# A change to a kernel

A Trainium2 kernel in Tile. Each change is traced through the code before it is run; then its result is given, and at the end why.

## The inputs

From the reference program:

~~~python
D_MODEL = 1024
BATCH = 1
SEQ = 2048
DEPTH = 1
EPS = 1e-6
CONV_WIDTH = 4
MIX_WIDTH = 2 * D_MODEL
ATT_HEAD_DIM = 64
ATT_WIDTH = MIX_WIDTH // 4
ATT_HEADS = ATT_WIDTH // ATT_HEAD_DIM
Q_BLOCK = 128
SSD_HEAD_DIM = 64
SSD_WIDTH = MIX_WIDTH // 2
SSD_HEADS = SSD_WIDTH // SSD_HEAD_DIM
SSD_GROUPS = 2
SSD_STATE = 128
SSD_CHUNK = 128
SSD_CONV_DIM = SSD_WIDTH + 2 * SSD_GROUPS * SSD_STATE
DT_MIN = 0.001
DT_MAX = 0.1
LRU_WIDTH = MIX_WIDTH // 4
LRU_BLOCKS = 8
LRU_BLOCK_DIM = LRU_WIDTH // LRU_BLOCKS
LRU_C = 8.0
IN_SIZES = (ATT_WIDTH, ATT_WIDTH, ATT_WIDTH, ATT_WIDTH, ATT_HEADS,
            SSD_WIDTH, SSD_CONV_DIM, SSD_HEADS,
            LRU_WIDTH, LRU_WIDTH)
D_IN = sum(IN_SIZES)
kernel_name = 'hymba_fox_ssd_rglru_hybrid'
_drawn_inputs = setup_inputs
def setup_inputs(seed: int = 0) -> dict:
    key = jax.random.key(seed)
    ks = jax.random.split(key, 24)
    f32 = jnp.float32
    L = DEPTH
    nrm = lambda k, s: jax.random.normal(k, s, f32)
    x = nrm(ks[0], (BATCH, SEQ, D_MODEL))
    norm_g = 1.0 + 0.05 * nrm(ks[1], (L, D_MODEL))
    w_in = nrm(ks[2], (L, D_MODEL, D_IN)) * D_MODEL ** -0.5
    q_norm_g = 1.0 + 0.05 * nrm(ks[3], (L, ATT_HEAD_DIM))
    k_norm_g = 1.0 + 0.05 * nrm(ks[4], (L, ATT_HEAD_DIM))
    forget_b = jax.random.uniform(ks[5], (L, ATT_HEADS), f32, minval=1.0, maxval=4.0)
    ssd_conv_w = nrm(ks[6], (L, CONV_WIDTH, SSD_CONV_DIM)) * CONV_WIDTH ** -0.5
    ssd_conv_b = 0.02 * nrm(ks[7], (L, SSD_CONV_DIM))
    dt0 = jnp.exp(jax.random.uniform(ks[8], (L, SSD_HEADS), f32) * (math.log(DT_MAX) - math.log(DT_MIN)) + math.log(DT_MIN))
    ssd_dt_bias = dt0 + jnp.log(-jnp.expm1(-dt0))
    ssd_a_log = jnp.log(jax.random.uniform(ks[9], (L, SSD_HEADS), f32, minval=1.0, maxval=16.0))
    ssd_d = 1.0 + 0.1 * nrm(ks[10], (L, SSD_HEADS))
    ssd_norm_g = 1.0 + 0.05 * nrm(ks[11], (L, SSD_WIDTH))
    lru_conv_w = nrm(ks[12], (L, CONV_WIDTH, LRU_WIDTH)) * CONV_WIDTH ** -0.5
    lru_conv_b = 0.02 * nrm(ks[13], (L, LRU_WIDTH))
    lru_w_a = nrm(ks[14], (L, LRU_BLOCKS, LRU_BLOCK_DIM, LRU_BLOCK_DIM)) * LRU_BLOCK_DIM ** -0.5
    lru_b_a = 0.02 * nrm(ks[15], (L, LRU_WIDTH))
    lru_w_x = nrm(ks[16], (L, LRU_BLOCKS, LRU_BLOCK_DIM, LRU_BLOCK_DIM)) * LRU_BLOCK_DIM ** -0.5
    lru_b_x = 0.02 * nrm(ks[17], (L, LRU_WIDTH))
    a_pow_c = jax.random.uniform(ks[18], (L, LRU_WIDTH), f32, minval=0.9, maxval=0.999)
    s = a_pow_c ** (1.0 / LRU_C)
    lru_lambda = jnp.log(s) - jnp.log1p(-s)
    w_out = nrm(ks[19], (L, MIX_WIDTH, D_MODEL)) * MIX_WIDTH ** -0.5
    return {'x': x, 'norm_g': norm_g, 'w_in': w_in, 'q_norm_g': q_norm_g, 'k_norm_g': k_norm_g,
            'forget_b': forget_b, 'ssd_conv_w': ssd_conv_w, 'ssd_conv_b': ssd_conv_b,
            'ssd_dt_bias': ssd_dt_bias, 'ssd_a_log': ssd_a_log, 'ssd_d': ssd_d,
            'ssd_norm_g': ssd_norm_g, 'lru_conv_w': lru_conv_w, 'lru_conv_b': lru_conv_b,
            'lru_w_a': lru_w_a, 'lru_b_a': lru_b_a, 'lru_w_x': lru_w_x, 'lru_b_x': lru_b_x,
            'lru_lambda': lru_lambda, 'w_out': w_out}
def setup_inputs(seed=0):
    import zlib
    import numpy as np
    out = dict(_drawn_inputs(seed))
    spreads = {}
    factors = {'q_norm_g': 8.0, 'k_norm_g': 8.0, 'ssd_conv_b': 3.497, 'lru_b_a': 64.0, 'lru_b_x': 52.417}
    for name, (base, spread) in spreads.items():
        noise = np.random.default_rng([zlib.crc32(name.encode()), seed]).standard_normal(out[name].shape)
        drawn = base * np.exp(spread * noise) if base else spread * noise
        out[name] = jnp.asarray(drawn.astype(out[name].dtype))
    for name, factor in factors.items():
        out[name] = (out[name] * factor).astype(out[name].dtype)
    return out
~~~

## The kernel

This version passes the check below. Parts that the changes do not touch are left out, as marked.

~~~python
from contextlib import ExitStack
import concourse.bass as bass
import concourse.tile as tile
from concourse import mybir
from concourse.masks import make_identity
from concourse._compat import with_exitstack
F32 = mybir.dt.float32
F32R = mybir.dt.float32r
I32 = mybir.dt.int32
BF16 = mybir.dt.bfloat16
AF = mybir.ActivationFunctionType
ALU = mybir.AluOpType
AX = mybir.AxisListType
PSUM = bass.MemoryType.PSUM
DRAM = bass.MemoryType.DRAM
P = 128
S = 2048
D = 1024
NT = S // P
KD = D // P
EPS = 1e-6
C_Q, C_K, C_V, C_ZA, C_F, C_ZS, C_X, C_DT, C_XL, C_ZL = (
    0, 512, 1024, 1536, 2048, 2056, 3080, 4616, 4632, 5144)
NEG = -1.0e30
NSL = 8
NQ = 4
QB = 5
FIRST = 12
RATE = 290
LEAD = 3
ZPOOL = True
LORD = "x0 x1 z0 g0 x2 z1 g1 x3 z2 z3 g2 g3"
LAG = 4
HP = 700
AHEAD = 1
AVL = 3
LT = 3
END = 14
MORE = 2
NDV = 3
UP, DOWN = (0, 1, 2, 3, 4, 5, 6, 7), (7, 6, 5, 4, 3, 2, 1, 0)
ORD = (DOWN,) + (UP,) * 6 + (DOWN,)
XB = 7
PB = (2, 3, 2, 1)
@with_exitstack
def hybrid_block(ctx, tc, x, norm_g, w_in, q_norm_g, k_norm_g, forget_b, ssd_conv_w, ssd_conv_b,
# ... lines 47 to 49 left out
    def tpool(**kw):
        if kw.get("space") is not DRAM:
            kw["reuse_waits"] = "tile"
        return tc.tile_pool(**kw)
    V, A, G, T = nc.vector, nc.scalar, nc.gpsimd, nc.tensor
    dma = nc.sync.dma_start
# ... lines 56 to 61 left out
    def dram(name, shape, dt=F32):
        return dp.tile(shape, dt, name=name, tag=name)
# ... lines 64 to 76 left out
    gt_d = [dram(f"gt_d{g}", [4, P, S]) for g in range(2)]
    at_d = dram("at_d", [4, P, S])
    lr_d = [dram(f"lr_d{m}", [P, S]) for m in range(4)]
    def ctile(name, shape, dt=F32):
        return cp.tile(shape, dt, name=name, tag=name)
    ident = ctile("ident", [P, P])
# ... lines 83 to 85 left out
    tri = ctile("tri", [P, P])
    G.affine_select(out=tri, in_=ones, pattern=[[1, P]], compare_op=ALU.is_ge, fill=0.0,
                    base=0, channel_multiplier=-1)
    drow = ctile("drow", [P, 16])
    G.dma_start(drow, ssd_d[0:1, :].partition_broadcast(P))
    NV = 102
# ... lines 92 to 95 left out
    CV = {}
    dt = ctile("dt", [P, NT, 16])
    etot = ctile("etot", [P, NT, 16])
    rsn = ctile("rsn", [P, NT, 2])
    lsp = ctile("lsp", [P, 4])
    nlsp = ctile("nlsp", [P, 4])
    def rsqrt(pool, y, v, n, tag):
        i1 = pool.tile([P, n], I32, name=f"{tag}_i", tag="rs_i")
        t = pool.tile([P, n], F32, name=f"{tag}_t", tag="rs_t")
        V.tensor_scalar(i1, v.bitcast(I32), 1, None, op0=ALU.logical_shift_right)
        V.tensor_scalar(y.bitcast(I32), i1, -1.0, float(0x5F3759DF), op0=ALU.mult, op1=ALU.add)
        for _ in range(3):
            V.tensor_tensor(t, y, v, op=ALU.mult)
            V.scalar_tensor_tensor(t, t, -0.5, y, op0=ALU.mult, op1=ALU.mult)
            V.scalar_tensor_tensor(y, t, 1.5, y, op0=ALU.add, op1=ALU.mult)
    def rsqrt1(pool, y, v, scale, tag):
        t = pool.tile([P, 1], F32, name=f"{tag}_t", tag="rs_t1")
        h = pool.tile([P, 1], F32, name=f"{tag}_h", tag="rs_h1")
        A.activation(t, v, AF.Sqrt, scale=scale, bias=eps)
        V.tensor_scalar(h, v, 0.5 * scale, 0.5 * EPS, op0=ALU.mult, op1=ALU.add)
        V.reciprocal(y, t)
        V.scalar_tensor_tensor(t, y, h, y, op0=ALU.mult, op1=ALU.mult)
        V.scalar_tensor_tensor(y, t, -1.5, y, op0=ALU.add, op1=ALU.mult)
    def softplus(pool, y, xin, shape, tag):
        def tmp(nm):
            return pool.tile(shape, F32, name=f"{tag}_{nm}", tag=f"sp_{nm}")
# ... lines 122 to 124 left out
        V.tensor_scalar(d, e, 1.0, None, op0=ALU.add)
        V.reciprocal(d, d)
        V.tensor_scalar(e, e, -1.0, 1.0, op0=ALU.mult, op1=ALU.add)
        V.tensor_tensor(e, e, d, op=ALU.mult)
        for _ in range(3):
            V.tensor_tensor(e, e, e, op=ALU.mult)
        V.tensor_scalar(d, e, 2.0, None, op0=ALU.add)
        V.reciprocal(d, d)
        V.tensor_tensor(e, e, d, op=ALU.mult)
        V.tensor_tensor(z2, e, e, op=ALU.mult)
# ... lines 135 to 137 left out
        V.scalar_tensor_tensor(p, p, 1.0, e, op0=ALU.add, op1=ALU.mult)
        V.tensor_scalar(ax, xin, 0.0, None, op0=ALU.max)
        V.scalar_tensor_tensor(y, p, 2.0, ax, op0=ALU.mult, op1=ALU.add)
# ... lines 141 to 143 left out
    psY = pb.enter_context(tpool(name="psY", bufs=3, space=PSUM))
# ... lines 145 to 149 left out
    for tb in range(4):
        up = upa if tb < 2 else upb
        uh.append([up.tile([P, 512], F32R, name=f"uh{tb}_{k}", tag=f"uh{tb}_{k}")
                   for k in range(KD)])
        ul.append([up.tile([P, 512], F32R, name=f"ul{tb}_{k}", tag=f"ul{tb}_{k}")
                   for k in range(KD)])
    gcount = [0]
    def weights(cols, rawp=wrp, eng=(V,)):
        n = sum(w for _, w in cols)
        i = gcount[0]
        gcount[0] += 1
        wh, wl = [], []
        for k in range(KD):
            raw = rawp.tile([P, n], F32, name=f"wr{i}_{k}", tag="wr")
            h = wp.tile([P, n], F32R, name=f"wh{i}_{k}", tag="wh")
            l = wp.tile([P, n], F32R, name=f"wl{i}_{k}", tag="wl")
            o = 0
            for c, w in cols:
                dma(raw[:, o:o + w], w_in[k * P:(k + 1) * P, c:c + w])
                o += w
            A.copy(h, raw)
            eng[k % len(eng)].tensor_tensor(l, raw, h.bitcast(F32), op=ALU.subtract)
            wh.append(h)
            wl.append(l)
        return wh, wl, n
    sgx = ExitStack()
    sg = sgx.enter_context(tpool(name="sg", bufs=1, side="right"))
    nacs, eacs, dec = (sg.tile([P, NT, 16], F32, name=nm) for nm in ("nacs", "eacs", "dec"))
# ... lines 178 to 181 left out
    with tpool(name="p0", bufs=2) as p0, tpool(name="p01", bufs=1) as p01, \
            tpool(name="px", bufs=XB) as px:
        xts = {}
        def load_x(t):
            xts[t] = px.tile([P, D], F32, name=f"xt{t}", tag="xt")
            dma(xts[t], xf[t * P:(t + 1) * P, :])
        ngr = p01.tile([8, P], F32, name="ngr")
# ... lines 189 to 194 left out
        pr = psY.tile([P, P], F32, name="pr", tag="Y")
        T.transpose(pr[:, 0:8], ngr, ident[0:8, 0:8])
        V.tensor_copy(ngc, pr[:, 0:8])
        rows = p01.tile([P, P], F32, name="rows")
        V.memset(rows, 0.0)
        r = 0
        def put(name, src, n):
            nonlocal r
            dma(rows[r:r + n, :], src)
            CV[name] = r
            r += n
# ... lines 206 to 221 left out
        def c1(name, i=0):
            j = CV[name] + i
            return cv[:, j:j + 1]
        dg = cvp.tile([P, 4, P], F32, name="dg", tag="stx")
        A.activation(p01.tile([P, 1], F32, name="tab"), eps, AF.Sqrt)
        def norm_x(tb):
            ss = p0.tile([P, 4], F32, name=f"ss{tb}", tag="ss")
            rs = p0.tile([P, 4], F32, name=f"rs{tb}", tag="rs")
            for i in range(4):
                t = tb * 4 + i
                if tb == 0 and i % 2:
                    sq = cv3.tile([P, D], BF16, name=f"sq{t}", tag="acc")
                    V.tensor_tensor_reduce(sq, xts[t], xts[t], 1.0, 0.0, ALU.mult, ALU.add,
                                           ss[:, i:i + 1])
                else:
                    sq = p01.tile([P, D], BF16, name=f"sq{t}", tag="sq")
# ... lines 238 to 255 left out
        for tb in range(4):
            if tb + AHEAD < 4:
                norm_x(tb + AHEAD)
            for k in range(KD):
                pt, tag = ((psY, "Y"), (pst, "pt"))[(tb * KD + k) % 5 % 2]
                pt = pt.tile([P, 512], F32, name=f"pu{tb}_{k}", tag=tag)
# ... lines 262 to 271 left out
            if tb == 0:
                pr = psY.tile([P, P], F32, name="pr2", tag="Y")
# ... lines 274 to 283 left out
    def proj_tok(w, t, name):
        wh, wl, n = w
        ps = psj.tile([P, 512], F32, name=name, tag="pj")
        h, l, sl = uh[t // 4], ul[t // 4], slice(t % 4 * P, t % 4 * P + P)
        for k in range(KD):
            T.matmul(ps[:, 0:n], h[k][:, sl], wh[k], start=(k == 0), stop=False)
            T.matmul(ps[:, 0:n], h[k][:, sl], wl[k], start=False, stop=False)
            T.matmul(ps[:, 0:n], l[k][:, sl], wh[k], start=False, stop=(k == KD - 1))
        return ps
    def proj_tok2(w, t2, name, space=None):
        wh, wl, n = w
        pp, tag = space or (psj, "pj")
        ps = pp.tile([P, 2, 256], F32, name=name, tag=tag)
        for k in range(KD):
            for i in range(2):
# ... lines 299 to 301 left out
                T.matmul(ps[:, i, :], h[k][:, sl], wh[k], start=(k == 0 and i == 0), stop=False,
                         skip_group_check=True)
                T.matmul(ps[:, i, :], h[k][:, sl], wl[k], start=False, stop=False,
                         skip_group_check=True)
                ins = T.matmul(ps[:, i, :], l[k][:, sl], wh[k], start=False, stop=last,
                               skip_group_check=True)
        anchor[0] = ins
        return ps
    anchor = [None, None]
    def proj_ch(w, m, tb, name):
        wh, wl, n = w
        ps = psj.tile([P, 512], F32, name=name, tag="pj")
        ms = slice(m * P, m * P + P)
        for k in range(KD):
            T.matmul(ps, wh[k][:, ms], uh[tb][k], start=(k == 0), stop=False)
            T.matmul(ps, wh[k][:, ms], ul[tb][k], start=False, stop=False)
            ins = T.matmul(ps, wl[k][:, ms], uh[tb][k], start=False, stop=(k == KD - 1))
        anchor[0] = ins
        return ps
    def group_v(vpool, g):
        cols = [(C_V + g * 256, 256)]
        if g == 0:
            cols += [(C_F, 8), (C_DT, 16)]
        w = weights(cols)
        for t2 in range(8):
            if g == 0:
                pss = [proj_tok(w, t2 * 2 + i, f"pv{g}_{t2 * 2 + i}") for i in range(2)]
            else:
                ps = proj_tok2(w, t2, f"pv{g}_{t2}")
                pss = [ps[:, i, :] for i in range(2)]
            for i, ps in enumerate(pss):
                t = t2 * 2 + i
                vs = vpool.tile([P, 4, P], F32R, name=f"vs{g}_{t}", tag="qk")
                pv = ps[:, 0:256].rearrange("p (h d) -> p h d", d=64)
                A.activation(vs[:, :, 64:128], pv, AF.Copy, scale=0.5)
                V.scalar_tensor_tensor(vs[:, :, 0:64], pv, 0.5, vs[:, :, 64:128].bitcast(F32),
                                       op0=ALU.mult, op1=ALU.subtract)
                if g == 0:
                    V.tensor_copy(etot[:, t, 0:8], ps[:, 256:264])
                    V.tensor_copy(dt[:, t, :], ps[:, 264:280])
                dma(v_d[t * P:(t + 1) * P, g * 4:g * 4 + 4, :], vs.bitcast(F32))
    def group_za(pool, vpool, g):
        w = weights([(C_ZA + g * 256, 256)])
        pend = []
        for tb in range(4):
            for mm in range(2):
                m = g * 2 + mm
                ps = proj_ch(w, mm, tb, f"pza{m}_{tb}")
                if g == 1 and tb == 2 and mm == 0:
                    anchor[1] = anchor[0]
                th = pool.tile([P, 512], F32, name=f"th{m}_{tb}", tag="sqq")
                A.activation(th, ps, AF.Tanh, scale=0.5)
                zt = vpool.tile([P, 512], F32, name=f"zt{m}_{tb}", tag="qk")
                V.scalar_tensor_tensor(zt, th, 1.0, ps, op0=ALU.add, op1=ALU.mult)
                for f in pend:
                    f()
                pend = [lambda zt=zt, m=m, tb=tb: dma(za_d[m][:, tb * 512:(tb + 1) * 512], zt)]
        for f in pend:
            f()
    def conv(pool, ps, prev, wname, bname, m, nm, ntile, acc, tag=""):
        rt = pool.tile([P, 515], F32, name=f"rt{nm}", tag="rt" + tag)
# ... lines 363 to 373 left out
    def gates(g1):
        dtb = g1.tile([P, 16], F32, name="dtb")
        alg = g1.tile([P, 16], F32, name="alg")
        fgb = g1.tile([P, 8], F32, name="fgb")
# ... lines 378 to 380 left out
        xd = g1.tile([P, NT, 16], F32, name="xd")
        V.tensor_tensor(xd, dt, dtb.unsqueeze(1).broadcast_to([P, NT, 16]),
                        op=ALU.add)
        fx = g1.tile([P, NT, 8], F32, name="fx")
# ... lines 385 to 390 left out
        adt2 = g1.tile([P, 256], F32, name="adt")
        adt = adt2.rearrange("p (a b) -> p a b", b=16)
        V.tensor_tensor(adt, dt, alg.unsqueeze(1).broadcast_to([P, NT, 16]), op=ALU.mult)
        acs2 = g1.tile([P, 256], F32, name="acs")
        pa = psY.tile([P, 512], F32, name="pacs", tag="Y")
# ... lines 396 to 399 left out
        pa = psY.tile([P, 512], F32, name="ptot", tag="Y")
# ... lines 401 to 406 left out
        V.tensor_tensor(dec, dec, dt, op=ALU.mult)
        ar = g1.tile([P, 2, P], F32, name="ar")
        for h in range(2):
            pq = psY.tile([P, 512], F32, name=f"par{h}", tag="Y")
# ... lines 411 to 415 left out
        lf = g1.tile([P, P], F32, name="lf")
        softplus(g1, lf, fx2, [P, P], "spf")
        V.tensor_scalar(lf, lf, -1.0, None, op0=ALU.mult)
        pc = psY.tile([P, 512], F32, name="pc", tag="Y")
        T.matmul(pc[:, 0:P], tri, lf, start=True, stop=True)
        cc = g1.tile([P, NT, 8], F32, name="cc")
        V.tensor_copy(cc.rearrange("p a b -> p (a b)"), pc[:, 0:P])
        pc = psY.tile([P, 512], F32, name="pc2", tag="Y")
        T.matmul(pc[:, 0:P], ones, lf, start=True, stop=True)
        tt = g1.tile([P, NT, 8], F32, name="tt")
# ... lines 426 to 430 left out
        pq = psY.tile([P, 512], F32, name="pct", tag="Y")
        T.transpose(pq[:, 0:P], cc.rearrange("p a b -> p (a b)"), ident)
        cr = g1.tile([P, P], F32, name="cr")
        V.tensor_copy(cr, pq[:, 0:P])
        ch = g1.tile([P, P], F32R, name="ch")
        cl = g1.tile([P, P], F32R, name="cl")
        V.tensor_copy(ch, cr)
        V.tensor_tensor(cl, cr, ch.bitcast(F32), op=ALU.subtract)
# ... lines 439 to 443 left out
    with tpool(name="cl", bufs=1) as cl, tpool(name="g1", bufs=1, side="right") as g1:
        for gq in range(6):
# ... lines 446 to 449 left out
            if gq == 3:
                ll = cl.tile([P, 4], F32, name="ll")
# ... lines 452 to 458 left out
            for tb in range(4):
                for mm in range(2):
# ... lines 461 to 463 left out
                    acc = cv3.tile([P, 512], F32, name=f"acc{nm}", tag="acc")
# ... lines 465 to 471 left out
                    if m < 10:
                        pt = pst.tile([P, 4, P], F32, name=f"ptx{nm}", tag="pt")
                        for i in range(4):
                            T.transpose(pt[:, i, :], acc[:, i * P:(i + 1) * P], ident)
                        st = cvp.tile([P, 4, P], F32, name=f"st{nm}", tag="stx")
# ... lines 477 to 486 left out
    def group_zs(gq):
        w = weights([(C_ZS + gq * 256, 256)], eng=(G, V))
        for t2 in range(8):
            ps = proj_tok2(w, t2, f"pzs{gq}_{t2}")
            zt = zp.tile([P, 2, 256], F32, name=f"zs{gq}_{t2}", tag="zs")
            A.activation(zt, ps, AF.Tanh, scale=0.5)
            V.scalar_tensor_tensor(zt, zt, 1.0, ps, op0=ALU.add, op1=ALU.mult)
            dst = zs_d[gq // 2][t2 * 256:(t2 + 1) * 256, (gq % 2) * 256:(gq % 2 + 1) * 256]
            dma(dst.rearrange("(i p) c -> p i c", p=P), zt)
    with tpool(name="lxs", bufs=2) as lxs, tpool(name="lp1", bufs=1) as lp1, tpool(name="lp", bufs=2) as pool:
        wbd = {}
        HB = 1024
        for m in range(4):
            w = weights([(C_XL + m * P, P), (C_ZL + m * P, P)], eng=(G, V))
            prev = [None]
            for nm, src in (("a", lru_w_a), ("x", lru_w_x)):
                wh = lp1.tile([P, P], F32R, name=f"bdh{nm}{m}", tag=f"bdh{nm}")
                wl = lp1.tile([P, P], F32R, name=f"bdl{nm}{m}", tag=f"bdl{nm}")
                wt = lp1.tile([P, P], F32, name=f"bd{nm}{m}", tag="bd")
# ... lines 506 to 513 left out
            def part(tb):
                return tb // 2, slice(tb % 2 * 512, tb % 2 * 512 + 512), f"l{m}_{tb}"
            def stage_x(tb):
                hb, sl, nm = part(tb)
                if tb % 2 == 0:
                    XC[hb] = pool.tile([P, HB], F32, name=f"XC{m}_{hb}", tag="XC")
                ps = proj_ch(w, 0, tb, f"pl{nm}")
                prev[0] = conv(pool, ps, prev[0], "lw", "lb", m, nm, 4, XC[hb][:, sl])
                xh = lxs.tile([P, 512], F32R, name=f"xh{nm}", tag="xh")
                xl = lxs.tile([P, 512], F32R, name=f"xl{nm}", tag="xl")
                A.copy(xh, XC[hb][:, sl])
                G.tensor_tensor(xl, XC[hb][:, sl], xh.bitcast(F32), op=ALU.subtract)
                xp[tb] = xh, xl
            def stage_z(tb):
                hb, sl, nm = part(tb)
                if tb % 2 == 0:
                    ZZ[hb] = lp1.tile([P, HB], F32, name=f"ZZ{m}_{hb}", tag="ZZ")
                pz = proj_ch(w, 1, tb, f"pz{nm}")
                t3 = pool.tile([P, 512], F32, name=f"tz{nm}", tag="t1")
# ... lines 533 to 540 left out
            def stage_g(tb):
                hb, sl, nm = part(tb)
                if tb % 2 == 0:
                    RA[hb] = pool.tile([P, HB], F32, name=f"RA{m}_{hb}", tag="RA")
                    MM[hb] = lp1.tile([P, HB], F32, name=f"MM{m}_{hb}", tag="MM")
                xc, ra, mm, zz = XC[hb], RA[hb], MM[hb], ZZ[hb]
                xh, xl = xp.pop(tb)
                def gate(k):
                    wh, wl = wbd[k, m]
                    pg = pst.tile([P, 512], F32, name=f"pg{k}{nm}", tag="pt")
                    T.matmul(pg, wh, xh, start=True, stop=False)
                    T.matmul(pg, wl, xh, start=False, stop=False)
                    T.matmul(pg, wh, xl, start=False, stop=True)
                    return pg
# ... lines 555 to 559 left out
                t1 = pool.tile([P, 512], F32, name=f"ti{nm}", tag="t1")
                A.activation(t1, pg, AF.Tanh, scale=0.5, bias=c1("bx", m))
                V.scalar_tensor_tensor(xc[:, sl], t1, 1.0, xc[:, sl], op0=ALU.add, op1=ALU.mult)
                t2 = pool.tile([P, 512], F32, name=f"tt{nm}", tag="t1")
# ... lines 564 to 575 left out
                hcol[0] = lp1.tile([P, 1], F32, name=f"hc{m}_{hb}", tag="hc")
# ... lines 577 to 583 left out
    group_zs(3)
    zpx.close()
    sx = ExitStack()
    s1 = sx.enter_context(tpool(name="s1", bufs=1, side="right"))
    s2 = sx.enter_context(tpool(name="s2", bufs=2, side="right"))
    state = [None, None]
    def ssd_unit(c, g):
        u = f"{c}_{g}"
        tsl = slice(c * P, (c + 1) * P)
        hs = slice(g * 8, g * 8 + 8)
        xs = s2.tile([P, 8, 64], F32, name=f"xs{u}", tag="xs")
        zz = s1.tile([P, 512], F32, name=f"zz{u}", tag="zz")
        bm = s2.tile([P, P], F32, name=f"bm{u}", tag="bm")
        bt = s2.tile([P, P], F32, name=f"bt{u}", tag="bt")
        ct = s2.tile([P, P], F32, name=f"ct{u}", tag="ct")
# ... lines 599 to 603 left out
        pc = psY.tile([P, 512], F32, name=f"cb{u}", tag="Y")
        T.matmul(pc[:, 0:P], bt, ct, start=True, stop=True)
        xd = s1.tile([P, 8, 64], F32, name=f"xd{u}", tag="xd")
        G.tensor_tensor(xd, xs, dt[:, c, hs].unsqueeze(2).broadcast_to([P, 8, 64]), op=ALU.mult)
        if c < NT - 1:
            xe = s1.tile([P, 8, 64], F32, name=f"xe{u}", tag="xe")
            G.tensor_tensor(xe, xs, dec[:, c, hs].unsqueeze(2).broadcast_to([P, 8, 64]),
                            op=ALU.mult)
        py = psY.tile([P, 512], F32, name=f"py{u}", tag="Y")
        for q in range(2):
            qs = slice(g * 8 + q * 4, g * 8 + q * 4 + 4)
            ab = s2.tile([P, 4, P], F32, name=f"ab{u}_{q}", tag="ab")
            dma(ab.rearrange("p h l -> p (h l)"),
                acs_d[c:c + 1, qs, :].rearrange("c h l -> c (h l)").partition_broadcast(P))
            G.affine_select(out=ab, in_=ab, pattern=[[0, 4], [1, P]], compare_op=ALU.is_ge,
                            fill=NEG, base=0, channel_multiplier=-1)
            for e in range(4):
                i = g * 8 + q * 4 + e
                A.activation(ab[:, e, :], ab[:, e, :], AF.Exp, bias=nacs[:, c, i:i + 1])
            V.tensor_tensor(ab, ab, pc[:, 0:P].unsqueeze(1).broadcast_to([P, 4, P]),
                            op=ALU.mult)
            for e in range(4):
                o = (q * 4 + e) * 64
                T.matmul(py[:, o:o + 64], ab[:, e, :], xd[:, q * 4 + e, :], start=True, stop=True)
        y = s2.tile([P, 8, 64], F32, name=f"y{u}", tag="y")
        y2 = y.rearrange("p h d -> p (h d)")
        G.tensor_tensor(xs, xs, drow[:, hs].unsqueeze(2).broadcast_to([P, 8, 64]), op=ALU.mult)
        V.tensor_tensor(y2, py, xs.rearrange("p h d -> p (h d)"), op=ALU.add)
        if state[g] is not None:
            po = psY.tile([P, 512], F32, name=f"po{u}", tag="Y")
            T.matmul(po, ct, state[g].rearrange("p h d -> p (h d)"), start=True, stop=True)
            yo = s1.tile([P, 8, 64], F32, name=f"yo{u}", tag="yo")
            V.tensor_tensor(yo, po.rearrange("p (h d) -> p h d", d=64),
                            eacs[:, c, hs].unsqueeze(2).broadcast_to([P, 8, 64]), op=ALU.mult)
            V.tensor_tensor(y, y, yo, op=ALU.add)
        V.tensor_tensor(y2, y2, zz, op=ALU.mult)
        sq = s1.tile([P, 512], F32, name=f"sqy{u}", tag="yo")
        A.activation(sq, y2, AF.Square, accum_out=rsn[:, c, g:g + 1])
        if c < NT - 1:
            pn = psY.tile([P, 512], F32, name=f"pn{u}", tag="Y")
            T.matmul(pn, bm, xe.rearrange("p h d -> p (h d)"), start=True, stop=True)
            if state[g] is None:
                st = s1.tile([P, 8, 64], F32, name=f"st{u}", tag=f"st{g}")
                V.tensor_copy(st.rearrange("p h d -> p (h d)"), pn)
            else:
                st = state[g]
                G.tensor_tensor(st, st, etot[:, c, hs].unsqueeze(2).broadcast_to([P, 8, 64]),
                                op=ALU.mult)
                V.tensor_tensor(st.rearrange("p h d -> p (h d)"), st.rearrange("p h d -> p (h d)"),
                                pn, op=ALU.add)
            state[g] = st
        def store():
            pt = psY.tile([P, 4, P], F32, name=f"pty{u}", tag="Y")
            for i in range(4):
                T.transpose(pt[:, i, :], y2[:, i * P:(i + 1) * P], ident)
            yt = s1.tile([P, 4, P], F32, name=f"yt{u}", tag="yt")
            A.copy(yt, pt)
            dma(gt_d[g][:, :, tsl].rearrange("i p t -> p i t"), yt)
        return store
    store = None
    for c in range(NT):
        for g in range(2):
            nxt = ssd_unit(c, g)
            if store is not None:
                store()
            store = nxt
    store()
    rs2 = rsn.rearrange("p a b -> p (a b)")
    V.tensor_scalar(rs2, rs2, 1.0 / 512.0, 4.0 * EPS, op0=ALU.mult, op1=ALU.add)
    rsv = s1.tile([P, NT * 2], F32, name="rsv")
    V.tensor_copy(rsv, rs2)
    rsqrt(s2, rs2, rsv, NT * 2, "rg")
    sx.close()
    sgx.close()
    cx = ExitStack()
    kc = cx.enter_context(tpool(name="kc", bufs=1, side="right"))
    kvA = cx.enter_context(tpool(name="kvA", bufs=1, side="right"))
    units = [(h, sb) for h in range(8) for sb in ORD[h]]
    zm = kc.tile([P, 640], F32, name="zm")
    G.memset(zm, 0.0)
    G.affine_select(out=zm[:, 512:640], in_=zm[:, 512:640], pattern=[[-1, P]],
                    compare_op=ALU.is_ge, fill=-NEG, base=0, channel_multiplier=1)
    onr = kc.tile([P, 65], F32R, name="onr")
    G.memset(onr[:, 0:64].bitcast(F32), 0.0)
    G.memset(onr[:, 64:65].bitcast(F32), 1.0)
    idr = kc.tile([P, P], F32R, name="idr")
    V.tensor_copy(idr, ident)
    zmt = kc.tile([P, P], F32R, name="zmt")
    V.tensor_scalar(zmt, tri, NEG, -NEG, op0=ALU.mult, op1=ALU.add)
    q3s, qxs = [], []
    def make_q(pool):
        i = len(q3s)
        q3 = pool.tile([P, 512], F32R, name=f"q3{i}")
        G.memset(q3[64:128, :].bitcast(F32), 0.0)
        G.memset(q3[64:66, :].bitcast(F32), 1.0)
        q3s.append(q3)
        qxs.append(pool.tile([P, 512], F32R, name=f"qx{i}"))
    for i in range(2):
        make_q(kc)
    k2s = {}
    def make_k2(b):
        k2 = (kvB if b else kvA).tile([P, S], F32R, name=f"k2{b}")
        G.memset(k2[64:128, :].bitcast(F32), 0.0)
        G.memset(k2[96:97, :].bitcast(F32), -1.0)
        k2s[b] = k2
    make_k2(0)
    heads = {}
    qs_ = {}
    def load_head(h):
        p, b = divmod(h, 2)
        hs = slice(b * 64, b * 64 + 64)
        pool = kvB if b else kvA
        k2 = k2s[b]
        kx = pool.tile([P, S], F32R, name=f"kx{h}", tag="kx")
        vv = pool.tile([P, NT, 130], F32R, name=f"vv{h}", tag="vv")
        dma(k2[0:64, :].bitcast(F32), qk_d["k", "h", p][hs, :])
        dma(k2[64:66, :].bitcast(F32), c_d[h].rearrange("i t l -> i (t l)"))
        dma(kx[0:64, :].bitcast(F32), qk_d["k", "l", p][hs, :])
        dma(kx[64:128, :].bitcast(F32), qk_d["k", "h", p][hs, :])
        dma(vv[:, :, 0:128].bitcast(F32), v_d[:, h, :].rearrange("(t p) c -> p t c", p=P))
        G.memset(vv[:, :, 128:130].bitcast(F32), 1.0)
        heads[h] = k2, kx, vv
    def load_q(j):
        h, sb = units[j]
        p, b = divmod(h, 2)
        hs = slice(b * 64, b * 64 + 64)
        q3, qx = q3s[j // 2 % 3], qxs[j // 2 % 3]
        sb -= sb % 2
        qs = slice(sb * 256, sb * 256 + 512)
        dma(q3[0:64, :].bitcast(F32), qk_d["q", "h", p][hs, qs])
        dma(qx[0:64, :].bitcast(F32), qk_d["q", "h", p][hs, qs])
        dma(qx[64:128, :].bitcast(F32), qk_d["q", "l", p][hs, qs])
        qs_[j // 2] = q3, qx
    def load_wo(ws, k0, half, last, behind=()):
        pl = [(k0 + i, n) for i in range(4) for n in range(2)]
        tags = [f"u{p}{half}_{k}" for k in range(KD) for p in "hl"]
        raw = {}
        def load(j):
            k, n = pl[j]
            if j + 1 < len(pl):
                raw[j] = [upa.tile([P, 512], F32, name=f"wor{k}_{n}", tag=tags[2 * j + 3])]
            else:
                raw[j] = last(f"wor{k}_{n}")
            m = 512 // len(raw[j])
            for i, r in enumerate(raw[j]):
                put = dma(r, w_out[k * P:(k + 1) * P, n * 512 + i * m:n * 512 + (i + 1) * m])
                if behind:
                    tc.add_manual_dep(put.ins, behind[-1].ins.name, mybir.DependencyInfo(
                        mybir.DependencyClass.NoSync, mybir.DependencyReason.DATA))
        load(0)
        yield
        for j, (k, n) in enumerate(pl):
            if j + 1 < len(pl):
                load(j + 1)
            h = upa.tile([P, 512], F32R, name=f"woh{k}_{n}", tag=tags[2 * j])
            l = upa.tile([P, 512], F32R, name=f"wol{k}_{n}", tag=tags[2 * j + 1])
            m = 512 // len(raw[j])
            for i, r in enumerate(raw[j]):
                hc, lc = h[:, i * m:(i + 1) * m], l[:, i * m:(i + 1) * m]
                if 4 <= k < 12:
                    g = c1("sg", k - 4)
                    A.activation(hc, r, AF.Copy, scale=g)
                    V.scalar_tensor_tensor(lc, r, g, hc.bitcast(F32), op0=ALU.mult,
                                           op1=ALU.subtract)
                else:
                    A.copy(hc, r)
                    V.tensor_tensor(lc, r, hc.bitcast(F32), op=ALU.subtract)
            ws[k, n] = (h, l)
            yield
    with tpool(name="ap", bufs=2) as pool, tpool(name="ap1", bufs=1) as ap1, \
            tpool(name="qkp", bufs=QB) as qkp:
        for p in range(4):
            w = weights([(C_Q + p * P, P), (C_K + p * P, P)])
            for th in range(8 // NQ):
                ss = pool.tile([P, NQ, 8], F32, name=f"sqk{p}_{th}", tag="sqk")
                rs = pool.tile([P, NQ, 8], F32, name=f"rqk{p}_{th}", tag="rqk")
                qks = []
                for i in range(NQ):
                    t2 = th * NQ + i
                    qk = qkp.tile([P, 2, 256], F32, name=f"qk{p}_{t2}", tag="qk")
# ... lines 784 to 786 left out
                    sq = ap1.tile([P, 2, 256], F32, name=f"sq{p}_{t2}", tag="sqq")
# ... lines 788 to 793 left out
                for i, qk in enumerate(qks):
# ... lines 795 to 798 left out
                    pt = pst.tile([P, 2, 256], F32, name=f"ptq{p}_{t2}", tag="pt")
# ... lines 800 to 804 left out
                    for j, (wn, gn) in enumerate((("q", "qg"), ("k", "kg"))):
                        sh = pool.tile([P, 256], F32R, name=f"sth{p}_{t2}_{j}", tag="sth")
                        sl = pool.tile([P, 256], F32R, name=f"stl{p}_{t2}_{j}", tag="stl")
# ... lines 808 to 816 left out
            if p == 2:
                load_head(0)
                load_q(0)
    ws = [{}, {}, {}, {}]
    for _ in load_wo(ws[0], 12, 0, lambda nm: [
            wrp.tile([P, 256], F32, name=f"{nm}_{i}", tag="wr") for i in range(2)]):
        pass
    pb.close()
    pcx = ExitStack()
    o2 = cx.enter_context(tpool(name="o2", bufs=2))
# ... lines 827 to 833 left out
    kvB = cx.enter_context(tpool(name="kvB", bufs=1))
# ... lines 835 to 840 left out
    mzs = [a1.tile([P, 97], F32, name=f"mz{i}") for i in range(4)]
    for mz in mzs:
        G.memset(mz, 0.0)
    U = [{} for _ in units]
    marks = {"P": [], "A": [], "V": []}
    def maxima(j):
# ... lines 847 to 849 left out
        def first():
            if j % 2 and j + 1 < len(units):
                load_q(j + 1)
            za = a5.tile([64, 256], F32, name=f"za{j}", tag="za")
            u["za"] = za
            p, b = divmod(h, 2)
            dma(za, za_d[p][b * 64:b * 64 + 64, sb * 256:(sb + 1) * 256])
            if j % 8 == 4 and h < 7:
                load_head(h + 1)
        def chunk(i, c0):
# ... lines 860 to 866 left out
            if c0 == 0 and nc_ > 1:
                u["mc"] = a2.tile([P, 4], F32, name=f"mc{j}_{i}", tag="mc")
            ps = psS.tile([P, 512], F32, name=f"S{j}_{i}_{c0}", tag="S")
            T.matmul(ps[:, 0:w], q3[0:96, o:o + P], k2[0:96, c0:c0 + w], start=True, stop=True)
            to = col if nc_ == 1 else u["mc"][:, c0 // 512:c0 // 512 + 1]
            if c0 + w == n:
                jk = a1.tile([P, 512], BF16, name=f"jk{j}_{i}", tag="jk")
# ... lines 874 to 884 left out
    def flip(j, pm):
        h, sb = units[j]
        q3 = qs_[j // 2][0]
        o = (sb % 2) * 256
        T.transpose(pm[0:97, :], mzs[j % 4], ident)
        A.copy(q3[96:97, o:o + P], pm[64:65, :])
        A.copy(q3[96:97, o + P:o + 256], pm[96:97, :])
    def score(j, kp):
        h, sb = units[j]
        u = U[j]
        k2, kx, vv = heads[h]
        q3, qx = qs_[j // 2]
        o = (sb % 2) * 256
        last = kp == sb
        n = 384 if last else 512
        pt = psT.tile([P, 512], F32, name=f"T{j}_{kp}", tag="T")
# ... lines 901 to 912 left out
        ph = a5.tile([P, 512], F32R, name=f"ph{j}_{kp}", tag="ph")
        pl = a5.tile([P, 512], F32R, name=f"pl{j}_{kp}", tag="pl")
        marks["A"].append(A.activation(ph[:, 0:n], pt[:, 0:n], AF.Exp, scale=-1.0))
        A.activation(pt[:, 0:n], pt[:, 0:n], AF.Exp, scale=-1.0)
        marks["V"].append(V.tensor_tensor(pl[:, 0:n], pt[:, 0:n], ph[:, 0:n].bitcast(F32),
                                          op=ALU.subtract))
        u[kp] = ph, pl
        e = ph.bitcast(F32)
        if not last:
            if kp == 0:
                u["acc"] = e
            elif kp == 1:
                acc = a2.tile([P, 512], F32, name=f"ac{j}", tag="ac")
# ... lines 926 to 930 left out
        w = a2.tile([P, 256], F32, name=f"w{j}", tag="w")
# ... lines 932 to 937 left out
        u["ah"] = a2.tile([P, 256], F32R, name=f"ah{j}", tag="ah")
        u["al"] = a2.tile([P, 256], F32R, name=f"al{j}", tag="al")
# ... lines 940 to 942 left out
    def av(j, kp):
# ... lines 944 to 946 left out
        if kp == 0:
            u["O"] = psO.tile([P, 512], F32, name=f"O{j}", tag="O")
# ... lines 949 to 959 left out
    def finish(j):
# ... lines 961 to 965 left out
        to = a2.tile([64, 256], F32, name=f"to{j}", tag="to")
        su = a3.tile([1, 256], F32, name=f"su{j}", tag="su")
# ... lines 968 to 975 left out
        def store():
            dma(at_d[p][b * 64:b * 64 + 64, cs], u["za"])
            dma(s_d[qt, h:h + 1, :].rearrange("i o t -> o i t"),
                su.rearrange("o (i t) -> o i t", i=2))
            if h < 7:
                return
            sr = a1.tile([16, P], F32, name=f"sr{j}", tag="sr")
            dma(sr, s_d[qt].rearrange("i h t -> (i h) t"))
            V.reciprocal(sr, sr)
            dma(r_d[qt].rearrange("i h t -> (i h) t"), sr)
            later(lambda: ready.add(sb), 4)
# ... lines 987 to 989 left out
    def mix(t, k0, kind):
        tsl = slice(t * P, (t + 1) * P)
        mh = o2.tile([P, 4, P], F32R, name=f"mh{t}_{k0}", tag="mh")
        ml = o2.tile([P, 4, P], F32R, name=f"ml{t}_{k0}", tag="ml")
        mt = o2.tile([P, 4, P], F32, name=f"mt{t}_{k0}", tag="mt")
        if kind == "att":
            dma(mt, at_d[:, :, tsl].rearrange("i p t -> p i t"))
            rb = o4.tile([P, 4, P], F32, name=f"rb{t}", tag="xr")
# ... lines 998 to 1010 left out
        G.tensor_tensor(ml, mt, mh.bitcast(F32), op=ALU.subtract)
        return mh, ml
    def half(t, n, i, parts, xr):
        k0, kind = SEQ[i]
        mh, ml = parts
        ps = pso["P"].tile([P, 512], F32, name=f"po{t}_{n}_{k0}", tag="P")
# ... lines 1017 to 1028 left out
    SEQ = ((12, "lru"), (8, 1), (4, 0), (0, "att"))
# ... lines 1030 to 1032 left out
    def later(f, n=2):
        if clock[0] is None:
            f()
        else:
            late.append((clock[0] + n, f))
    def run_late(t):
        clock[0] = t
        while late and (t is None or late[0][0] <= t):
            late.pop(0)[1]()
    def wo_last(nm):
        return [o4.tile([P, 512], F32, name=nm, tag="xr")]
    loads = []
    def sweeps():
        for i in range(2):
            more = load_wo(ws[i + 1], SEQ[i + 1][0], 1 - i, wo_last, loads)
            xrs = {}
            def load_xr(j):
                t, n = divmod(j, 2)
                if t < NT:
                    xrs[j] = o4.tile([P, 512], F32, name=f"xr{t}_{n}_{i}", tag="xr")
                    loads.append(dma(xrs[j], (pt_d if i else xf)[
                        t * P:(t + 1) * P, n * 512:n * 512 + 512]))
            load_xr(0)
            cur = mix(0, *SEQ[i])
            for t in range(NT):
                nxt = mix(t + 1, *SEQ[i]) if t + 1 < NT else None
                for n in range(2):
                    load_xr(t * 2 + n + 1)
                    xr = xrs.pop(t * 2 + n)
                    yield from half(t, n, i, cur, xr)
                    def store(xr=xr, t=t, n=n):
                        dma(pt_d[t * P:(t + 1) * P, n * 512:n * 512 + 512], xr)
                    if t < NT - 1:
# ... lines 1066 to 1074 left out
        xs = {}
# ... lines 1076 to 1082 left out
        for w, (t, i) in enumerate(work):
            tsl = slice(t * P, (t + 1) * P)
            if i == 2:
                xs[t] = o3.tile([P, D], F32, name=f"xo{t}", tag="xo")
# ... lines 1087 to 1105 left out
    with tc.high_priority(offset=HP), tc.issue_after(anchor[1].ins):
# ... lines 1107 to 1111 left out
        flip(0, psS.tile([P, P], F32, name="pm0", tag="S"))
    count = [0, FIRST]
    def fill(ins):
        count[0] += 1
        marks["P"].append(ins)
        want = FIRST + count[0] * RATE // 288 + MORE * max(0, count[0] - 288 + END)
        while want > count[1]:
            with ExitStack() as behind:
                for m in marks.values():
                    behind.enter_context(tc.issue_after(m[max(0, len(m) - 1 - LAG)].ins))
                if next(filler):
                    break
            count[1] += 1
    tasks = [(j, kp) for j, (h, sb) in enumerate(units) for kp in range(sb + 1)]
    begin = [tasks.index((j, 0)) for j in range(len(units))]
# ... lines 1127 to 1133 left out
        ins = None
# ... lines 1135 to 1151 left out
    for _ in filler:
        pass
    cx.close()
_INS = ['x', 'norm_g', 'w_in', 'q_norm_g', 'k_norm_g', 'forget_b', 'ssd_conv_w', 'ssd_conv_b',
        'ssd_dt_bias', 'ssd_a_log', 'ssd_d', 'ssd_norm_g', 'lru_conv_w', 'lru_conv_b', 'lru_w_a',
        'lru_b_a', 'lru_w_x', 'lru_b_x', 'lru_lambda', 'w_out']
_OUTS = [((1, 2048, 1024), 'float32')]
def kernel(**inputs):
# ... lines 1160 to 1166 left out
    for name in _INS:
        a = _np.ascontiguousarray(inputs[name])
        arrays[f"in_{name}_dram"] = a
        args.append(nc.dram_tensor(f"in_{name}_dram", a.shape, _mybir.dt.from_np(a.dtype), kind="ExternalInput").ap())
    for i, (shape, dtype) in enumerate(_OUTS):
        dt = _mybir.dt.from_np(_np.dtype(dtype))
        args.append(nc.dram_tensor(f"out_{i}_dram", shape, dt, kind="ExternalOutput").ap())
# ... lines 1174 to 1179 left out
~~~

## The check

Each version is built for the chip and then run in the instruction-level simulator with its race detector on. The run must end, and the outputs must be finite and agree with the reference within bounds. A version can fail by a data race, a semaphore race, a deadlock, NaN or inf, wrong values, a read of memory that it has not written, or a refusal by the build. The simulator fills memory that was never written with NaN and refuses most reads of bytes that still belong to an earlier tile. Tile gives a tile its slot at its first write; tiles of one tag take their slots in the order in which the code first writes them, while other ready work may be reordered; a deadlock over slots is found when the kernel is built.

## Change 1, to the kernel above

~~~diff
--- before.py
+++ after.py
@@ -41,6 +41,7 @@
 UP, DOWN = (0, 1, 2, 3, 4, 5, 6, 7), (7, 6, 5, 4, 3, 2, 1, 0)
 ORD = (DOWN,) + (UP,) * 6 + (DOWN,)
 XB = 7
+SPAN = 184
 PB = (2, 3, 2, 1)
 @with_exitstack
 def hybrid_block(ctx, tc, x, norm_g, w_in, q_norm_g, k_norm_g, forget_b, ssd_conv_w, ssd_conv_b,
@@ -153,11 +154,21 @@
                    for k in range(KD)])
         ul.append([up.tile([P, 512], F32R, name=f"ul{tb}_{k}", tag=f"ul{tb}_{k}")
                    for k in range(KD)])
+    anchor = [None, None]
+    between = [None]
+    def tick(ins):
+        if between[0] is not None:
+            between[0](ins)
     gcount = [0]
     def weights(cols, rawp=wrp, eng=(V,)):
         n = sum(w for _, w in cols)
         i = gcount[0]
         gcount[0] += 1
+        if between[0] is not None:
+            with tc.high_priority(offset=HP):
+                return split_weights(cols, rawp, eng, i, n)
+        return split_weights(cols, rawp, eng, i, n)
+    def split_weights(cols, rawp, eng, i, n):
         wh, wl = [], []
         for k in range(KD):
             raw = rawp.tile([P, n], F32, name=f"wr{i}_{k}", tag="wr")
@@ -305,9 +316,10 @@
                          skip_group_check=True)
                 ins = T.matmul(ps[:, i, :], l[k][:, sl], wh[k], start=False, stop=last,
                                skip_group_check=True)
+            if k % 2:
+                tick(ins)
         anchor[0] = ins
         return ps
-    anchor = [None, None]
     def proj_ch(w, m, tb, name):
         wh, wl, n = w
         ps = psj.tile([P, 512], F32, name=name, tag="pj")
@@ -316,6 +328,8 @@
             T.matmul(ps, wh[k][:, ms], uh[tb][k], start=(k == 0), stop=False)
             T.matmul(ps, wh[k][:, ms], ul[tb][k], start=False, stop=False)
             ins = T.matmul(ps, wl[k][:, ms], uh[tb][k], start=False, stop=(k == KD - 1))
+            if k % 2:
+                tick(ins)
         anchor[0] = ins
         return ps
     def group_v(vpool, g):
@@ -586,8 +600,9 @@
     sx = ExitStack()
     s1 = sx.enter_context(tpool(name="s1", bufs=1, side="right"))
     s2 = sx.enter_context(tpool(name="s2", bufs=2, side="right"))
+    s4 = sx.enter_context(tpool(name="s4", bufs=4, side="right"))
     state = [None, None]
-    def ssd_unit(c, g):
+    def ssd_unit(c, g, before):
         u = f"{c}_{g}"
         tsl = slice(c * P, (c + 1) * P)
         hs = slice(g * 8, g * 8 + 8)
@@ -609,10 +624,10 @@
             xe = s1.tile([P, 8, 64], F32, name=f"xe{u}", tag="xe")
             G.tensor_tensor(xe, xs, dec[:, c, hs].unsqueeze(2).broadcast_to([P, 8, 64]),
                             op=ALU.mult)
-        py = psY.tile([P, 512], F32, name=f"py{u}", tag="Y")
+        abs_ = []
         for q in range(2):
             qs = slice(g * 8 + q * 4, g * 8 + q * 4 + 4)
-            ab = s2.tile([P, 4, P], F32, name=f"ab{u}_{q}", tag="ab")
+            ab = s4.tile([P, 4, P], F32, name=f"ab{u}_{q}", tag="ab")
             dma(ab.rearrange("p h l -> p (h l)"),
                 acs_d[c:c + 1, qs, :].rearrange("c h l -> c (h l)").partition_broadcast(P))
             G.affine_select(out=ab, in_=ab, pattern=[[0, 4], [1, P]], compare_op=ALU.is_ge,
@@ -622,19 +637,27 @@
                 A.activation(ab[:, e, :], ab[:, e, :], AF.Exp, bias=nacs[:, c, i:i + 1])
             V.tensor_tensor(ab, ab, pc[:, 0:P].unsqueeze(1).broadcast_to([P, 4, P]),
                             op=ALU.mult)
-            for e in range(4):
-                o = (q * 4 + e) * 64
-                T.matmul(py[:, o:o + 64], ab[:, e, :], xd[:, q * 4 + e, :], start=True, stop=True)
-        y = s2.tile([P, 8, 64], F32, name=f"y{u}", tag="y")
-        y2 = y.rearrange("p h d -> p (h d)")
-        G.tensor_tensor(xs, xs, drow[:, hs].unsqueeze(2).broadcast_to([P, 8, 64]), op=ALU.mult)
-        V.tensor_tensor(y2, py, xs.rearrange("p h d -> p (h d)"), op=ALU.add)
+            abs_.append(ab)
+        yield
+        last[1]()
         if state[g] is not None:
             po = psY.tile([P, 512], F32, name=f"po{u}", tag="Y")
             T.matmul(po, ct, state[g].rearrange("p h d -> p (h d)"), start=True, stop=True)
             yo = s1.tile([P, 8, 64], F32, name=f"yo{u}", tag="yo")
             V.tensor_tensor(yo, po.rearrange("p (h d) -> p h d", d=64),
                             eacs[:, c, hs].unsqueeze(2).broadcast_to([P, 8, 64]), op=ALU.mult)
+        yield
+        py = psY.tile([P, 512], F32, name=f"py{u}", tag="Y")
+        for q, ab in enumerate(abs_):
+            for e in range(4):
+                o = (q * 4 + e) * 64
+                T.matmul(py[:, o:o + 64], ab[:, e, :], xd[:, q * 4 + e, :], start=True, stop=True)
+            yield
+        y = s2.tile([P, 8, 64], F32, name=f"y{u}", tag="y")
+        y2 = y.rearrange("p h d -> p (h d)")
+        G.tensor_tensor(xs, xs, drow[:, hs].unsqueeze(2).broadcast_to([P, 8, 64]), op=ALU.mult)
+        V.tensor_tensor(y2, py, xs.rearrange("p h d -> p (h d)"), op=ALU.add)
+        if state[g] is not None:
             V.tensor_tensor(y, y, yo, op=ALU.add)
         V.tensor_tensor(y2, y2, zz, op=ALU.mult)
         sq = s1.tile([P, 512], F32, name=f"sqy{u}", tag="yo")
@@ -652,63 +675,35 @@
                 V.tensor_tensor(st.rearrange("p h d -> p (h d)"), st.rearrange("p h d -> p (h d)"),
                                 pn, op=ALU.add)
             state[g] = st
+        before()
         def store():
             pt = psY.tile([P, 4, P], F32, name=f"pty{u}", tag="Y")
             for i in range(4):
                 T.transpose(pt[:, i, :], y2[:, i * P:(i + 1) * P], ident)
             yt = s1.tile([P, 4, P], F32, name=f"yt{u}", tag="yt")
             A.copy(yt, pt)
-            dma(gt_d[g][:, :, tsl].rearrange("i p t -> p i t"), yt)
-        return store
-    store = None
-    for c in range(NT):
-        for g in range(2):
-            nxt = ssd_unit(c, g)
-            if store is not None:
-                store()
-            store = nxt
-    store()
-    rs2 = rsn.rearrange("p a b -> p (a b)")
-    V.tensor_scalar(rs2, rs2, 1.0 / 512.0, 4.0 * EPS, op0=ALU.mult, op1=ALU.add)
-    rsv = s1.tile([P, NT * 2], F32, name="rsv")
-    V.tensor_copy(rsv, rs2)
-    rsqrt(s2, rs2, rsv, NT * 2, "rg")
-    sx.close()
-    sgx.close()
+            last[1] = lambda: dma(gt_d[g][:, :, tsl].rearrange("i p t -> p i t"), yt)
+        last[0] = store
+    last = [lambda: None, lambda: None]
+    def ssd_steps():
+        for c in range(NT):
+            for g in range(2):
+                yield from ssd_unit(c, g, last[0])
+                yield
+        last[0]()
+        last[1]()
+        rs2 = rsn.rearrange("p a b -> p (a b)")
+        V.tensor_scalar(rs2, rs2, 1.0 / 512.0, 4.0 * EPS, op0=ALU.mult, op1=ALU.add)
+        rsv = s1.tile([P, NT * 2], F32, name="rsv")
+        V.tensor_copy(rsv, rs2)
+        rsqrt(s2, rs2, rsv, NT * 2, "rg")
     cx = ExitStack()
-    kc = cx.enter_context(tpool(name="kc", bufs=1, side="right"))
-    kvA = cx.enter_context(tpool(name="kvA", bufs=1, side="right"))
     units = [(h, sb) for h in range(8) for sb in ORD[h]]
-    zm = kc.tile([P, 640], F32, name="zm")
-    G.memset(zm, 0.0)
-    G.affine_select(out=zm[:, 512:640], in_=zm[:, 512:640], pattern=[[-1, P]],
-                    compare_op=ALU.is_ge, fill=-NEG, base=0, channel_multiplier=1)
-    onr = kc.tile([P, 65], F32R, name="onr")
-    G.memset(onr[:, 0:64].bitcast(F32), 0.0)
-    G.memset(onr[:, 64:65].bitcast(F32), 1.0)
-    idr = kc.tile([P, P], F32R, name="idr")
-    V.tensor_copy(idr, ident)
-    zmt = kc.tile([P, P], F32R, name="zmt")
-    V.tensor_scalar(zmt, tri, NEG, -NEG, op0=ALU.mult, op1=ALU.add)
-    q3s, qxs = [], []
-    def make_q(pool):
-        i = len(q3s)
-        q3 = pool.tile([P, 512], F32R, name=f"q3{i}")
-        G.memset(q3[64:128, :].bitcast(F32), 0.0)
-        G.memset(q3[64:66, :].bitcast(F32), 1.0)
-        q3s.append(q3)
-        qxs.append(pool.tile([P, 512], F32R, name=f"qx{i}"))
-    for i in range(2):
-        make_q(kc)
-    k2s = {}
-    def make_k2(b):
-        k2 = (kvB if b else kvA).tile([P, S], F32R, name=f"k2{b}")
-        G.memset(k2[64:128, :].bitcast(F32), 0.0)
-        G.memset(k2[96:97, :].bitcast(F32), -1.0)
-        k2s[b] = k2
-    make_k2(0)
+    kp_ = {}
     heads = {}
     qs_ = {}
+    q3s, qxs = [], []
+    k2s = {}
     def load_head(h):
         p, b = divmod(h, 2)
         hs = slice(b * 64, b * 64 + 64)
@@ -734,6 +729,41 @@
         dma(qx[0:64, :].bitcast(F32), qk_d["q", "h", p][hs, qs])
         dma(qx[64:128, :].bitcast(F32), qk_d["q", "l", p][hs, qs])
         qs_[j // 2] = q3, qx
+    kc = kvA = kvB = zm = onr = idr = zmt = None
+    def make_q(pool):
+        i = len(q3s)
+        q3 = pool.tile([P, 512], F32R, name=f"q3{i}")
+        G.memset(q3[64:128, :].bitcast(F32), 0.0)
+        G.memset(q3[64:66, :].bitcast(F32), 1.0)
+        q3s.append(q3)
+        qxs.append(pool.tile([P, 512], F32R, name=f"qx{i}"))
+    def make_k2(b):
+        k2 = (kvB if b else kvA).tile([P, S], F32R, name=f"k2{b}")
+        G.memset(k2[64:128, :].bitcast(F32), 0.0)
+        G.memset(k2[96:97, :].bitcast(F32), -1.0)
+        k2s[b] = k2
+    def begin():
+        nonlocal kc, kvA, zm, onr, idr, zmt
+        sx.close()
+        sgx.close()
+        kc = cx.enter_context(tpool(name="kc", bufs=1, side="right"))
+        kvA = cx.enter_context(tpool(name="kvA", bufs=1, side="right"))
+        zm = kc.tile([P, 640], F32, name="zm")
+        G.memset(zm, 0.0)
+        G.affine_select(out=zm[:, 512:640], in_=zm[:, 512:640], pattern=[[-1, P]],
+                        compare_op=ALU.is_ge, fill=-NEG, base=0, channel_multiplier=1)
+        onr = kc.tile([P, 65], F32R, name="onr")
+        G.memset(onr[:, 0:64].bitcast(F32), 0.0)
+        G.memset(onr[:, 64:65].bitcast(F32), 1.0)
+        idr = kc.tile([P, P], F32R, name="idr")
+        V.tensor_copy(idr, ident)
+        zmt = kc.tile([P, P], F32R, name="zmt")
+        V.tensor_scalar(zmt, tri, NEG, -NEG, op0=ALU.mult, op1=ALU.add)
+        for i in range(2):
+            make_q(kc)
+        make_k2(0)
+        load_head(0)
+        load_q(0)
     def load_wo(ws, k0, half, last, behind=()):
         pl = [(k0 + i, n) for i in range(4) for n in range(2)]
         tags = [f"u{p}{half}_{k}" for k in range(KD) for p in "hl"]
@@ -772,6 +802,18 @@
             yield
     with tpool(name="ap", bufs=2) as pool, tpool(name="ap1", bufs=1) as ap1, \
             tpool(name="qkp", bufs=QB) as qkp:
+        ssd = ssd_steps()
+        done = [0, 0]
+        def scan(ins):
+            done[0] += 1
+            while done[1] >= 0 and done[1] * SPAN < done[0] * 160:
+                done[1] += 1
+                with tc.high_priority(offset=HP), tc.issue_after(ins.ins):
+                    if next(ssd, 0) == 0:
+                        done[1] = -1
+                if done[1] < 0:
+                    begin()
+        between[0] = scan
         for p in range(4):
             w = weights([(C_Q + p * P, P), (C_K + p * P, P)])
             for th in range(8 // NQ):
@@ -814,9 +856,7 @@
                 group_v(qkp, 1)
             elif p > 1:
                 group_za(ap1, qkp, p - 2)
-            if p == 2:
-                load_head(0)
-                load_q(0)
+        between[0] = None
     ws = [{}, {}, {}, {}]
     for _ in load_wo(ws[0], 12, 0, lambda nm: [
             wrp.tile([P, 256], F32, name=f"{nm}_{i}", tag="wr") for i in range(2)]):
~~~

### Trace

1. The diff in order.
- `SPAN = 184` is added.
- `anchor` moves up; `between` and `tick` are new; `weights` is split, with a high-priority path.
- `proj_tok2` and `proj_ch` call `tick(ins)` after odd `k`, four times per call.
- New pool `s4` (bufs=4, right side) holds tag "ab".
- `ssd_unit` becomes a generator with parameter `before`. `po` now comes before `py` in tag "Y", and the `y` code follows `py`.
- The gt_d DMA moves out of `store()` into `last[1]`.
- `ssd_steps` wraps the loop and the `rsn` work. `begin()` wraps the pool closing, the kc/kvA constants, `load_head(0)` and `load_q(0)`.
- `scan` drives the generator from the ap projections, and `between[0] = None` ends it.

2. Does the generator finish before `between[0]` is cleared? Each unit yields once after the ab loop, once after `po`, twice in the `py` loop, and once in `ssd_steps`, so 5. With 32 units that is 160 yields, and the 161st `next` runs the tail and returns 0. A plain `yield` returns None, and `None == 0` is False, so no early stop occurs. Call 161 needs `160*184 < done[0]*160`, first true at tick 185. Supply: q/k projections give 4 × 8 × 4 = 128 if each p makes eight `proj_tok2` calls (that call line is left out), `group_v(…, 1)` gives 32, and two `group_za` give 64, for 224. The tail is reached, in the q/k work of p = 3. `done[1] = -1` then stops the loop.

3. Names. `nonlocal kc, kvA, zm, onr, idr, zmt` finds its bindings in the chained None assignment. `make_k2` sees the outer `kvB`, needed only for b = 1. The later list `begin = [tasks.index(...)]` rebinds `begin`, but only after the ap block, when `scan` no longer runs. `anchor[1]` is set in `group_za` g = 1, before its use. All names resolve.

4. Space. Right side during the scan:
- sg is 3 × 1024 = 3072.
- s1 holds zz, xd, xe, yo, st0, st1 and yt at 2048 each, plus rsv 128, which is 14464.
- s2 is xs 4096, bm/bt/ct 3072, y 4096, rs_i/rs_t 512, or 11776.
- s4 is 8192.

The sum is 37504. The earlier companions of ap were kc (2560 + 288 + 512 + 512 + 8192 = 12064) and kvA (8192 + 8192 + 8320 = 24704), or 36768. Growth is 736 bytes. The left total includes pools on left-out lines and cannot be formed, so a refusal is neither shown nor excluded.

5. PSUM tag "Y", three slots. In a unit `pc` is read last by the second ab multiply. Then come `po` (read by `yo`), `py` (read by `y2`), `pn` (read by the state), and `pty` of the previous unit (read by `A.copy`). Each reader is written before the next tile but two, so no slot cycle arises. The projections use "pj", a different bank, so a scan matmul with `start=True` cannot clear bits of the open projection group: the Trainium skill's PSUM page limits that clear to the bank the output touches.

6. SBUF slots across units. `y` has two slots: y of unit u+1 takes the slot of u-1, whose last reader, `store` of u-1, ran in `before()` of unit u. `yo` has one slot: `yo` is consumed by `y + yo` before `sq` takes it. Four ab slots serve two per unit. `state[g]` is read by `po` before the G multiply alters it, in program order, which Tile tracks. These hold.

7. The deferred store. The parameter is evaluated when the generator is created, so `ssd_unit(c, g, last[0])` carries the store of unit u-1. Run by hand:
- Unit 0: `last[1]()` does nothing, `before()` does nothing, `last[0] = store0`.
- Unit 1: `last[1]()` does nothing; `before()` = store0 writes yt0 and sets `last[1]` = dma0.
- Unit 2: `last[1]()` issues dma0; `before()` sets dma1.
- Unit 16: `last[1]()` issues dma14; `before()` sets dma15.
- Unit 31: `last[1]()` issues dma29; `before()` = store30 writes yt30 and sets `last[1]` = dma30; `last[0]` = store31.

8. Is dma30 issued in the tail? The tail is `last[0]()` followed by `last[1]()`. The first runs store31, whose last line `last[1] = lambda: dma(...)` replaces dma30 with dma31. The second issues dma31. No call to `last[1]` lies between store30 and store31, since the only other one is in `ssd_unit` after its first yield, and no unit 32 exists. So dma30 is never issued. yt30 is written and dropped, and its slot goes to yt31.

9. What is missing. Unit 30 is c = 15, g = 0, with tsl = 1920:2048. Therefore `gt_d[0][:, :, 1920:2048]`, four blocks of 128 × 128 floats, has no writer: `gt_d` is a DRAM tile and the only printed write to it is this DMA. The first version issued the DMA inside each `store()`, and so wrote unit 30.

10. Is it read? `SEQ` contains `(4, 0)`, the SSD group 0 part, and token tiles run to t = 15. The gt_d load inside `mix` is on left-out lines, but the printed parts give this kind no other source for rows 4..7 of the output projection. Its slice for t = 15 is exactly the unwritten one. The memory holds NaN fill, and the product would spread it to output rows 1920..2047.

11. Remaining places. `begin()` runs in p = 3: `load_head(0)` reads head 0 of pair p = 0 and both halves of `v_d`, all traced earlier. `rsn` for unit 30 is still written by its `accum_out`. The right-side pools close in stack order (sx, then sgx) before kc opens. `issue_after(ins.ins)` points to an already traced matmul, so its edges run forward.

12. Weighing. The lost DMA of unit 30 is certain on every schedule and involves no race. Space is only an open possibility with 736 bytes of growth. The forecast is a read of DRAM bytes that were never written, in the `mix` of token tile 15 for SSD group 0; if that read is let through, the NaN fill would be seen instead.

Verdict before the run: it reads memory that it has not written, or goes out of bounds (chance of passing: 3 in 100).

### Result

The version produced NaN or inf.

~~~text
NonfiniteError: gt_d0_95 has 65536 nan elements, 100%
~~~

## Trying a fix

Steps 8 and 9 found this: `gt_d0_95` fits `gt_d[0]`, and 65536 is 4 × 128 × 128, unit 30's block; the 100% is therefore likely of the slice read. The tail must call `last[1]` before `last[0]()` replaces it and store31 retakes the "yt" slot.

~~~diff
--- before.py
+++ after.py
@@ -691,4 +691,5 @@
                 yield from ssd_unit(c, g, last[0])
                 yield
+        last[1]()
         last[0]()
         last[1]()
~~~

The tail now issues dma30, then store31, then dma31, so all 32 blocks of `gt_d` have a writer. The DMA of yt30 is traced before yt31 is written, so the single "yt" slot passes on in order, as between earlier units. No tile, yield or tick is added, so space and the 161 calls stay as they were. What remains is a value or race fault that the NaN hid; the build and most of the run were already passed. Chance of passing: 91 in 100.

The patched version passed the check.

The run confirms that draining `last[1]` ahead of the final store cures the fault; the patched version was not run on a chip. The added call supplies a transfer that was missing. With one "yt" slot, the copy of unit 31 has to wait for that transfer anyway, so no needed overlap and no part of the change is given up. That "most of the run" had already passed rests on left-out lines.

## Why change 1 failed

The deciding rule comes from the code: a store's DMA is issued only when `last[1]()` runs before the next `store` overwrites `last[1]`. The passing kernel issued the DMA inside `store()` itself, so no pending lambda could be lost.

A chip would be harmed too: by the code the transfer is never issued, so the block would hold whatever DRAM held before, and it should feed output rows 1920 to 2047 (not run).

The trace in hindsight. The forecast was right about the cause, though step 12 expected "a read of DRAM bytes that were never written" as the first report and kept the NaN fill as the alternative; the message reports NaN in `gt_d0_95`.

Step 8 decided it, on the hand run in step 7, and both hold. Step 11 names too much where it has `load_head(0)` read "both halves of `v_d`": the slice `v_d[:, h, :]` takes head 0 alone, which does not touch the verdict. Recounted: 160 yields plus the tail call, reached at tick 185 of 224; 37504 − 36768 = 736 bytes.

The result settles step 4's open space doubt, since the build succeeded. Step 10 rested on left-out lines of `mix`, step 2 on the unprinted `proj_tok2` call, step 4 on left-side pools. The patched version passed, so no second fault showed behind the first.

To carry over. When a change defers an action into a single pending holder that the next step overwrites, run the drain after the last loop trip by hand and count that every unit's action is issued, the last but one included.
